# A change to a kernel

A Trainium2 kernel in Tile. Each change is traced through the code before it is run; then its result is given, and at the end why.

## The inputs

From the reference program:

~~~python
D_MODEL = 1024
BATCH = 1
SEQ = 2048
DEPTH = 1
CHUNK = 64
N_LEFT_CHUNKS = 8
A_HEADS = 8
A_HEAD_DIM = 64
A_WIDTH = A_HEADS * A_HEAD_DIM
REL_CLIP = 128
R_HEADS = 8
R_KEY_DIM = 64
R_VAL_DIM = 128
R_QK_WIDTH = R_HEADS * R_KEY_DIM
R_V_WIDTH = R_HEADS * R_VAL_DIM
ROPE_BASE = 10000.0
NORM_EPS = 1e-6
GN_EPS = 1e-5
NEG_INF = -1e30
IN_SPLITS = (A_WIDTH, A_WIDTH, A_WIDTH, A_WIDTH, R_QK_WIDTH, R_QK_WIDTH, R_V_WIDTH, R_V_WIDTH, D_MODEL, D_MODEL)
IN_WIDTH = 4 * A_WIDTH + 2 * R_QK_WIDTH + 2 * R_V_WIDTH + 2 * D_MODEL
kernel_name = "hybrid_chunk_attn_retention_gated"
_drawn_inputs = setup_inputs
def setup_inputs(seed: int = 0) -> dict:
    key = jax.random.key(seed)
    ks = jax.random.split(key, 10)
    x = jax.random.normal(ks[0], (BATCH, SEQ, D_MODEL), jnp.float32)
    norm_gain = 1.0 + 0.01 * jax.random.normal(ks[1], (DEPTH, D_MODEL), jnp.float32)
    w_in = jax.random.normal(ks[2], (DEPTH, D_MODEL, IN_WIDTH), jnp.float32) * D_MODEL ** -0.5
    rel_bias = 0.5 * jax.random.normal(ks[3], (DEPTH, A_HEADS, 2 * REL_CLIP + 1), jnp.float32)
    gn_gain = 1.0 + 0.01 * jax.random.normal(ks[4], (DEPTH, R_V_WIDTH), jnp.float32)
    w_out_attn = jax.random.normal(ks[5], (DEPTH, A_WIDTH, D_MODEL), jnp.float32) * A_WIDTH ** -0.5
    w_out_ret = jax.random.normal(ks[6], (DEPTH, R_V_WIDTH, D_MODEL), jnp.float32) * R_V_WIDTH ** -0.5
    w_out = jax.random.normal(ks[7], (DEPTH, D_MODEL, D_MODEL), jnp.float32) * D_MODEL ** -0.5
    final_gain = 1.0 + 0.01 * jax.random.normal(ks[8], (D_MODEL,), jnp.float32)
    return {"x": x, "norm_gain": norm_gain, "w_in": w_in, "rel_bias": rel_bias,
            "gn_gain": gn_gain, "w_out_attn": w_out_attn, "w_out_ret": w_out_ret,
            "w_out": w_out, "final_gain": final_gain}
def setup_inputs(seed=0):
    import zlib
    import numpy as np
    out = dict(_drawn_inputs(seed))
    spreads = {}
    factors = {'norm_gain': 7.951, 'rel_bias': 5.108, 'gn_gain': 8.0, 'final_gain': 5.996}
    for name, (base, spread) in spreads.items():
        noise = np.random.default_rng([zlib.crc32(name.encode()), seed]).standard_normal(out[name].shape)
        drawn = base * np.exp(spread * noise) if base else spread * noise
        out[name] = __import__('jax').numpy.asarray(drawn.astype(out[name].dtype))
    for name, factor in factors.items():
        out[name] = (out[name] * factor).astype(out[name].dtype)
    return out
~~~

## The kernel

This version passes the check below. Parts that the changes do not touch are left out, as marked.

~~~python
from collections import deque
from contextlib import ExitStack
import numpy as np
import concourse.bass as bass
import concourse.tile as tile
from concourse import mybir
from concourse._compat import with_exitstack
from concourse.masks import make_identity
F32 = mybir.dt.float32
F32R = mybir.dt.float32r
BF16 = mybir.dt.bfloat16
I32 = mybir.dt.int32
AF = mybir.ActivationFunctionType
ALU = mybir.AluOpType
AX = mybir.AxisListType
PSUM = bass.MemoryType.PSUM
DRAM = bass.MemoryType.DRAM
P = 128
SEQ = 2048
DM = 1024
CHUNK = 64
HEADS = 8
HD = 64
DV = 128
B = 512
NB = SEQ // B
T = 256
WIN = 640
ROPE_BASE = 10000.0
NORM_EPS = 1e-6
GN_EPS = 1e-5
MASK = 1e30
RSQRT_MAGIC = 1597463007.0
C_QA, C_KA, C_VA, C_GA = 0, 512, 1024, 1536
C_QR, C_KR, C_VR, C_GR = 2048, 2560, 3072, 4096
C_MA, C_MR = 5120, 6144
AHEAD = 3
PARTS = 8
RAWS = 3
SUMS = 4
CS = 6
E_PROJ = 21
E_ATT = 14
E_RET = 19
E_MRG = 20
PR_BUFS = 4
ATT_FILLS = (1.0, 1.25)
RET_FILLS = (2.7, 3.3)
TR_LATER = 16
KR_LATER = 30
YR_FROM = 2
YR_EVERY = 2
ONE = 31
# ... lines 54 to 72 left out
):
    nc = tc.nc
    gammas = [1.0 - 2.0 ** (-5.0 - h) for h in range(HEADS)]
    const = ctx.enter_context(tc.tile_pool(name="const", bufs=1))
    res = ctx.enter_context(tc.tile_pool(name="res", bufs=1))
    wp = ctx.enter_context(tc.tile_pool(name="wp", bufs=1))
    small = ctx.enter_context(tc.tile_pool(name="small", bufs=4))
    ps_acc = ctx.enter_context(tc.tile_pool(name="ps_acc", bufs=4, space=PSUM))
    dram = ctx.enter_context(tc.tile_pool(name="dram", bufs=1, space=DRAM))
    phase = [None]
    epool, xpool = [None], [None]
    def r32(ap):
        return ap.bitcast(F32)
    def ACC(name):
        return ps_acc.tile([P, 512], F32, tag="acc", name=name)
    def C(name, dt=F32):
        return wp.tile([P, 512], dt, tag="c", bufs=CS, name=name)
    def E(name, dt=F32, shape=(P, 512)):
        return epool[0].tile(list(shape), dt, tag="e", name=name)
    def TR(name):
        return xpool[0].tile([P, 512], F32, tag="tr", name=name)
    def D(name, shape, dt=F32):
        return dram.tile(list(shape), dt, name=name)
    def open_phase(name, e_bufs, tr_bufs=0):
        st = ExitStack()
        phase[0] = st
        epool[0] = st.enter_context(tc.tile_pool(name=f"e_{name}", bufs=e_bufs, reuse_waits="tile"))
        if tr_bufs:
            xpool[0] = st.enter_context(
                tc.tile_pool(name=f"tr_{name}", bufs=tr_bufs, space=PSUM, reuse_waits="tile")
            )
        return st
    class Ordered:
        def __init__(self, engine):
            self.engine = engine
        def __getattr__(self, name):
            op = getattr(self.engine, name)
            def call(*a, **k):
                return tc.keep_in_program_order(op(*a, **k))
            return call
    pe, act, dve, pool = Ordered(nc.tensor), nc.scalar, nc.vector, nc.gpsimd
    dma = nc.sync.dma_start
    ident = const.tile([P, P], F32, name="ident")
    make_identity(nc, ident)
    ng = const.tile([P, 8], F32, name="ng")
    nc.scalar.dma_start(ng, norm_gain.rearrange("o (k p) -> p (o k)", p=P))
    gn = const.tile([P, HEADS], F32, name="gn")
    nc.scalar.dma_start(gn, gn_gain.rearrange("o (k p) -> p (o k)", p=P))
    kdec = const.tile([P, 4, 8], F32, name="kdec")
    nc.scalar.dma_start(kdec, kdecay.rearrange("p (a b) -> p a b", a=4))
    NOH = 2 * ONE + 1
    ohr = const.tile([P, NOH + 32], F32R, name="ohr")
    flip = const.tile([P, P], F32, name="flip")
    nc.scalar.dma_start(flip, onehot[:, NOH + 32:NOH + 32 + P])
    R = [
        [res.tile([P, 4, B], F32R, tag=f"r{m}{n}", name=f"r{m}{n}") for n in range(2)]
# ... lines 129 to 150 left out
    def rsqrt(v, y, tmp, hv):
# ... lines 152 to 161 left out
        for _ in range(3):
            dve.tensor_tensor(tmp, y, y, ALU.mult)
            dve.tensor_tensor(tmp, tmp, hv, ALU.mult)
            dve.scalar_tensor_tensor(y, tmp, 1.5, y, ALU.add, ALU.mult)
    def split(dst_h, dst_l, src, eng=None):
        act.copy(dst_h, src)
        (eng or dve).tensor_tensor(dst_l, src, r32(dst_h), ALU.subtract)
    PRODUCTS = [(0, "b11", "x"), (4, "t2", "y"), (5, "t3", "v"), (1, "b21", "x"),
                (3, "t1", "z"), (2, "t4", "w"), (6, "b22", "z")]
    def to_parts(m, k, t, eng=None):
        split(R[m][0][:, k, :], R[m][1][:, k, :], t, eng)
    steps = [0]
# ... lines 174 to 176 left out
    hooks = {}
    def later(n, fn):
        deferred.append((steps[0] + n, len(deferred), fn))
        deferred.sort(key=lambda e: e[0])
    class Chunk:
        def __init__(self, job, c):
            self.job, self.c = job, c
            self.raw, self.parts, self.b = None, {}, None
            self.ps, self.started, self.done = {}, set(), set()
        def load(self):
            self.raw = []
            for j in range(self.job.kh):
                raw = wp.tile([P, 4, T], F32, tag="raw", bufs=RAWS, name=f"raw_{self.job.name}_{self.c}_{j}")
                dma(raw, self.job.stream(self.c, j))
                self.raw.append(raw)
        def half(self, j, c):
            return self.raw[j][:, :, c * P:(c + 1) * P]
        def make(self, key, src, eng):
            name = f"{self.job.name}_{self.c}_{key}"
            ws = [wp.tile([P, 4, P], F32R, tag="p", bufs=PARTS, name=f"w{i}_{name}") for i in "hl"]
            split(ws[0], ws[1], src, eng)
            self.parts[key] = ws
        def matmuls(self, o, ws, rs, start, stop):
            for k in range(4):
                mm = lambda a, b, first, last: pe.matmul(
                    o, a[:, k, :], b[:, k, :], start=first, stop=last, skip_group_check=True
                )
                mm(ws[0], rs[0], start and k == 0, False)
                mm(ws[0], rs[1], False, False)
                mm(ws[1], rs[0], False, stop and k == 3)
                if k < 3:
                    yield
        def bank(self, name):
            if name not in self.ps:
                self.ps[name] = ACC(f"ps_{self.job.name}_{self.c}_{name}")
            return self.ps[name]
    class Strassen(Chunk):
        def prepare(self, n):
            key = PRODUCTS[n][1]
            if self.b is None and (key[0] == "t" or not self.job.front):
                self.b = {f"b{j + 1}{c + 1}": self.half(j, c) for j in range(2) for c in range(2)}
                for dst, one, two in (("t1", "b12", "b11"), ("t2", "b22", "t1"), ("t3", "b12", "b22"), ("t4", "b21", "t2")):
                    t = wp.tile([P, 4, P], F32, tag="t", bufs=SUMS, name=f"{dst}_{self.job.name}_{self.c}")
                    pool.tensor_tensor(t, self.b[one], self.b[two], ALU.subtract)
                    self.b[dst] = t
            src = self.b[key] if key[0] == "t" else self.half(int(key[1]) - 1, int(key[2]) - 1)
            self.make(n, src, pool if n in self.job.lo_pool else dve)
        def product(self, n):
            job = self.job
            m, _, bank = PRODUCTS[n]
            o = self.bank(bank)
            first = bank not in self.started
            self.started.add(bank)
            yield from self.matmuls(o, self.parts.pop(n), R[m], first, True)
            name = f"{job.name}_{self.c}"
            ps, done = self.ps, self.done
            done.add(n)
            if n == 0:
                self.u2 = C(f"u2_{name}")
                act.copy(self.u2, ps["x"])
            elif n == 1:
                dve.tensor_tensor(self.u2, ps["y"], self.u2, ALU.add)
            elif n == 2:
                self.u3 = C(f"u3_{name}")
                dve.tensor_tensor(self.u3, ps["v"], self.u2, ALU.add)
            elif n == 3:
                job.epilogue(self.c, 0, 0, ps["x"], True)
            elif n == 4:
                c22 = C(f"c22_{name}")
                dve.tensor_tensor(c22, ps["z"], self.u3, ALU.add)
                job.epilogue(self.c, 1, 1, c22, False)
            elif n == 6:
                dve.tensor_tensor(self.u2, ps["z"], self.u2, ALU.add)
                job.epilogue(self.c, 0, 1, self.u2, False)
            if n in (4, 5) and 4 in done and 5 in done:
                dve.tensor_tensor(self.u3, ps["w"], self.u3, ALU.add)
                job.epilogue(self.c, 1, 0, self.u3, False)
    class Plain(Chunk):
        def at(self, n):
            kh = self.job.kh
            return n // (2 * kh), n // kh % 2, n % kh
        def prepare(self, n):
            c, i, j = self.at(n)
            if i == 0:
                self.make((c, j), self.half(j, c), dve)
        def product(self, n):
            job = self.job
            c, i, j = self.at(n)
            ws = self.parts[c, j] if i == 0 else self.parts.pop((c, j))
            if j == 0:
                self.got = job.before(self.c, i, c) if job.before else None
            o = self.bank((c, i))
            yield from self.matmuls(o, ws, R[job.resident[i, j]], j == 0, j == job.kh - 1)
            if j == job.kh - 1:
                job.epilogue(self.c, i, c, o, self.got)
    class Job:
        def __init__(self, name, n, stream, epilogue, lo_pool=(), kh=2, resident=None, before=None, front=0):
            self.name, self.kh, self.stream, self.epilogue = name, kh, stream, epilogue
            self.resident, self.lo_pool, self.before, self.front = resident, lo_pool, before, front
            self.chunks = [(Plain if resident else Strassen)(self, c) for c in range(n)]
            per = 7 if not resident else 4 * kh
            seq = [(c, n) for c in range(n) for n in range(per)]
            if front:
                seq = [(c, n) for c in range(front) for n in (0, 3)]
                seq += [(c, n) for c in range(front) for n in (5, 1, 2, 4, 6)]
                seq += [(c, n) for c in range(front, n) for n in range(7)]
            self.seq = [(self.chunks[c], n) for c, n in seq]
            self.size = 4 * len(self.seq)
    def dense(jobs):
        seq = [(job, ch, n) for job in jobs for ch, n in job.seq]
        order = [ch for job in jobs for ch in job.chunks]
        following = dict(zip(order, order[1:]))
        order[0].load()
        ready = 0
        seen = set()
        for at, (job, ch, n) in enumerate(seq):
            if ch not in seen:
                seen.add(ch)
                if ch in following:
                    following[ch].load()
            while ready < len(seq) and ready <= at + AHEAD:
                seq[ready][1].prepare(seq[ready][2])
                ready += 1
            yield from ch.product(n)
            for fn in hooks.get((job.name, ch.c, n), ()):
                fn()
            yield
    def step():
        steps[0] += 1
        while deferred and deferred[0][0] <= steps[0]:
            deferred.pop(0)[2]()
        try:
            next(stream[0])
        except StopIteration:
            while deferred:
                deferred.pop(0)[2]()
            return False
        return True
    def fill(n):
        credit[0] += n
        while credit[0] >= 1.0 and steps[0] < limit[0] and step():
            credit[0] -= 1.0
        credit[0] = min(credit[0], 1.0)
    def run_to(n):
        while steps[0] < n and step():
            pass
    gain = []
    def normed(toks, name, dve_too=False):
        n = len(toks)
        ss = small.tile([P, n, 2], F32, tag="ss", bufs=2, name=f"ss_{name}")
        rs, tm, hv, sq = (
            small.tile([P, n], F32, tag=f"n{v}", bufs=2, name=f"n{v}_{name}") for v in range(4)
        )
        xs = []
        for t, tok in enumerate(toks):
            xs.append([E(f"x_{name}_{t}_{f}") for f in range(2)])
            for f in range(2):
                dma(xs[t][f], x[0, tok:tok + P, 512 * f:512 * f + 512])
        for t in range(n):
            for f in range(2):
                junk = E(f"junk_{name}_{t}_{f}", BF16)
                if dve_too and f:
                    dve.tensor_tensor_reduce(
                        junk, xs[t][f], xs[t][f], 1.0, 0.0, ALU.mult, ALU.add, ss[:, t, f:f + 1]
                    )
                else:
                    act.activation(junk, xs[t][f], AF.Square, accum_out=ss[:, t, f:f + 1])
        dve.tensor_reduce(sq, ss, AX.X, ALU.add)
        dve.tensor_scalar(sq, sq, 1.0 / DM, NORM_EPS, ALU.mult, ALU.add)
        rsqrt(sq, rs, tm, hv)
        for t in range(n):
            for f in range(2):
                dve.scalar_tensor_tensor(xs[t][f], xs[t][f], rs[:, t:t + 1], gain[f], ALU.mult, ALU.mult)
        return xs
    def turned(src, name):
        ps = TR(f"pst_{name}")
        for k in range(4):
            pe.transpose(ps[:, k * P:(k + 1) * P], src[:, k * P:(k + 1) * P], ident)
        return ps
    def combos(t, a11, a12, a21, a22, name):
        s1, s2, s4 = (E(f"s{n}_{name}") for n in (1, 2, 4))
        pool.tensor_tensor(s1, a21, a22, ALU.add)
        dve.tensor_tensor(a21, a21, a11, ALU.subtract)
        dve.tensor_tensor(s2, s1, a11, ALU.subtract)
        pool.tensor_tensor(s4, a12, s2, ALU.subtract)
        return s1, s2, a21, s4
    def start_up():
        def into(m, t, src, eng=None):
            h, l = (R[m][n][:, :, t * P:(t + 1) * P] for n in range(2))
            split(h, l, src.rearrange("p (k c) -> p k c", k=4), eng)
        kept = []
        for g in range(2):
            xs = normed([(2 * g + t) * P for t in range(2)], f"0_{g}", True)
            for t in range(2):
                a = []
                for j in range(2):
                    ps = turned(xs[t][j], f"0_{g}_{t}_{j}")
                    into(j, 2 * g + t, ps)
                    a.append(E(f"a1{j + 1}_0_{g}_{t}"))
                    act.copy(a[j], ps)
                kept.append(a)
        yield
        for g in range(2):
            xs = normed([B + (2 * g + t) * P for t in range(2)], f"1_{g}", True)
            for tt in range(2):
                t = 2 * g + tt
                a = []
                for j in range(2):
                    ps = turned(xs[tt][j], f"1_{t}_{j}")
                    a.append(E(f"a2{j + 1}_0_{t}"))
                    act.copy(a[j], ps)
                into(2, t, a[1])
                s = combos(t, *kept[t], *a, f"0_{t}")
                for m, src in zip((4, 5, 3, 6), (s[1], s[2], s[0], s[3])):
                    into(m, t, src)
        yield
    def second_half(t):
        a, xs = [], []
        def rows(i):
            xs.extend(normed([(2 + i) * B + t * P], f"s1_{i}_{t}")[0])
        def turn(i):
            for j in range(2):
                ps = turned(xs[2 * i + j], f"s1_{i}_{t}_{j}")
                a.append(E(f"a{i}{j}_s1_{t}"))
                act.copy(a[-1], ps)
        def finish():
            s1, s2, s3, s4 = combos(t, *a, f"s1_{t}")
            for m, src in ((0, a[0]), (1, a[1]), (2, a[3]), (3, s1), (4, s2), (5, s3), (6, s4)):
                dma(
                    cscr[m][:, :, t * P:(t + 1) * P].rearrange("k p c -> p k c"),
                    src.rearrange("p (k c) -> p k c", k=4),
                )
        def go():
            rows(0)
            later(14, lambda: turn(0))
            later(20, lambda: rows(1))
            later(34, lambda: turn(1))
            later(38, finish)
        return go
    def reload(m):
        for k in range(4):
            a = E(f"hl_{m}_{k}")
            dma(a, cscr[m][k])
            to_parts(m, k, a, pool if k == 3 else dve)
    def w_stream(w, cols, n=2):
        def stream(c, j):
            rows = w.shape[1] // n
            return w[0, rows * j:rows * j + rows, cols[c]:cols[c] + T].rearrange("(k p) f -> p k f", p=P)
        return stream
    def plain(src, ps, name):
        if not ps:
            return src
        t = E(name)
        act.copy(t, src)
        return t
    def transposes(src, name):
        tr = TR(name)
        for t in range(4):
            pe.transpose(tr[:, t * P:(t + 1) * P], src[:, t * P:(t + 1) * P], ident)
        return tr
    def halves(t):
        return r32(t).rearrange("p (u n) -> p u n", u=2)
    def ep_qa(cc, b, j, src, ps):
        p = 2 * cc + j
        qh = E(f"qah_{b}_{p}", F32R)
        ql = E(f"qal_{b}_{p}", F32R)
        act.mul(qh, src, -0.125)
        dve.scalar_tensor_tensor(ql, src, -0.125, r32(qh), ALU.mult, ALU.subtract)
        dma(r32(qascr[p][b][:, :, 0, :]), halves(qh))
        dma(r32(qascr[p][b][:, :, 1, :]), halves(ql))
    def ep_ka(cc, b, j, src, ps):
        p = 2 * cc + j
        kh = E(f"kah_{b}_{p}", F32R)
        kl = E(f"kal_{b}_{p}", F32R)
        split(kh, kl, src)
        for i in range(2):
            dma(r32(kascr[2 * p + i][b][0:64, :]), r32(kh[64 * i:64 * i + 64, :]))
            dma(r32(kascr[2 * p + i][b][64:128, :]), r32(kl[64 * i:64 * i + 64, :]))
    def ep_va(cc, b, j, src, ps):
        p = 2 * cc + j
        v = plain(src, ps, f"vat_{b}_{p}")
        def rest():
            tr = transposes(v, f"trva_{b}_{p}")
            pv = tr.rearrange("p (t i d) -> p i t d", t=4, i=2)
            for i in range(2):
                vt = E(f"vat_{b}_{p}_{i}", F32R, (P, 4, P))
                split(vt[:, :, 0:HD], vt[:, :, HD:P], pv[:, i])
                dma(r32(vascr[2 * p + i][b]), r32(vt).rearrange("p t c -> p (t c)"))
        later(TR_LATER, rest)
    def rotary(src, c, s, name):
        xs = E(f"xs_{name}")
        for i in range(4):
            act.copy(xs[32 * i:32 * i + 32], src[32 * (i ^ 1):32 * (i ^ 1) + 32])
        r = E(f"r_{name}")
        dve.tensor_tensor(r, src, c, ALU.mult)
        pool.tensor_tensor(xs, xs, s, ALU.mult)
        dve.tensor_tensor(r, r, xs, ALU.add)
        return r
    tables = {}
    def load_tables(kind, cc, s):
        for i, j in ((0, 0), (1, 1), (1, 0), (0, 1)):
            b, p = 2 * s + i, 2 * cc + j
            key, src = (("k", b), rot_k[:, :, b * B:(b + 1) * B]) if kind == "k" else (
                ("q", p, b), rot_q[:, p, :, b * B:(b + 1) * B])
            if kind == "k" and j != i:
                continue
            tables[key] = [E(f"cs_{kind}_{cc}_{b}_{p}_{n}") for n in range(2)]
            for n in range(2):
                dma(tables[key][n], src[n])
    def ep_kr(cc, b, j, src, ps):
        p = 2 * cc + j
        nm = f"k_{b}_{p}"
# ... lines 489 to 492 left out
        for i in range(2):
            for n, t in enumerate((kh, kl)):
# ... lines 495 to 497 left out
                )
        def rest():
            pk = transposes(r, f"trkr_{b}_{p}")
            kd = E(f"kd_{nm}", shape=(P, 8, HD))
# ... lines 502 to 514 left out
    def ep_qr(cc, b, j, src, ps):
        p = 2 * cc + j
        nm = f"q_{b}_{p}"
        r = rotary(src, *tables["q", p, b], nm)
        qh = E(f"qrh_{nm}", F32R)
        ql = E(f"qrl_{nm}", F32R)
        split(qh, ql, r)
        dma(r32(qrscr[p][b][:, :, 0, :]), halves(qh))
        dma(r32(qrscr[p][b][:, :, 1, :]), halves(ql))
    def ep_vr(cc, b, j, src, ps):
        h = 2 * cc + j
        nm = f"{b}_{h}"
        v = plain(src, ps, f"vrt_{nm}")
        def rest():
            tr = transposes(v, f"trvr_{nm}")
            pv = tr.rearrange("p (t d) -> p t d", t=4)
            sm = small.tile([P, 4], F32, tag="vsum", name=f"vsum_{nm}")
# ... lines 532 to 541 left out
        later(TR_LATER, rest)
    def ep_gate(dst, silu):
        def epilogue(cc, b, j, src, ps):
            nm = f"g_{steps[0]}_{b}_{cc}_{j}"
            g = C(nm) if ps or silu else src
            act.activation(g, src, AF.Tanh, scale=0.5)
            if silu:
                dve.scalar_tensor_tensor(g, g, 1.0, src, ALU.add, ALU.mult)
            dma(dst[2 * cc + j][b], g)
        return epilogue
    def projection(name, s, kinds, lo_pool=(), front=0):
        cols = [col + T * cc for col, _, cc in kinds]
        def epilogue(c, i, j, src, ps):
            kinds[c][1](kinds[c][2], 2 * s + i, j, src, ps)
        for c, (col, _, cc) in enumerate(kinds):
            if col in (C_KR, C_QR):
                hooks[name, c - 1, 4] = [lambda cc=cc, k="k" if col == C_KR else "q": load_tables(k, cc, s)]
        return Job(name, len(kinds), w_stream(w_in, cols), epilogue, lo_pool, front=front)
    QA, KA, VA, KR, QR, VR = (
# ... lines 561 to 564 left out
    QKV = [QA[0], KA[0], KR[0], VA[0], VR[0], QR[0], KA[1], VR[1], KR[1], QA[1], VR[2], QR[1], VA[1], VR[3]]
    GATES = [(C_GA, ep_gate(uascr, True), cc) for cc in range(2)]
# ... lines 567 to 569 left out
    def fill_ya(s, i, m):
        for k in range(4):
            b = 2 * s + i
            a, u = E(f"ya_{k}_{b}"), E(f"yu_{k}_{b}")
            dma(a, oascr[k][b])
            dma(u, uascr[k][b])
            (pool if k % 2 else dve).tensor_tensor(a, a, u, ALU.mult)
            to_parts(m, k, a)
    def finish_yr(h, b):
        a, u = E(f"yr_{h}_{b}"), E(f"yv_{h}_{b}")
        dma(a, orscr[h // 2][b][h % 2])
        dma(u, urscr[h][b])
        dve.scalar_tensor_tensor(a, a, gn[:, h:h + 1], u, ALU.mult, ALU.mult)
        rb = TR(f"rb_{h}_{b}")
        row = NOH + 8 * b + h
        def rest():
            pe.matmul(rb, ohr[:, row:row + 1].broadcast_to([P, P]), rrow, start=True, stop=True)
            dve.tensor_tensor(a, rb, a, ALU.mult)
            dma(yrscr[h][b], a)
        later(8, rest)
    def fill_yr(s, i, j, m):
        for k in range(4):
            h, b = 4 * j + k, 2 * s + i
            a = E(f"yq_{h}_{b}")
            dma(a, yrscr[h][b])
            to_parts(m, k, a)
    def before_ba(s):
        def load(c, i, j):
            d, b = 2 * c + j, 2 * s + i
            g = E(f"ga_{d}_{b}")
            dma(g, mascr[d][b])
            return g
        return load
    def ep_ba(s):
        def epilogue(c, i, j, ps, g):
            dve.scalar_tensor_tensor(g, g, 1.0, ps, ALU.add, ALU.mult)
            dma(tascr[2 * c + j][2 * s + i], g)
        return epilogue
    def before_br(s):
        def load(c, i, j):
            d, b = 2 * c + j, 2 * s + i
            g, ta = E(f"gr_{d}_{b}"), E(f"ta_{d}_{b}")
            dma(g, mrscr[d][b])
            dma(ta, tascr[d][b])
            return g, ta
        return load
    def ep_br(s):
        def epilogue(c, i, j, ps, got):
            g, ta = got
            dve.scalar_tensor_tensor(g, g, 1.0, ps, ALU.add, ALU.mult)
            pool.tensor_tensor(g, g, ta, ALU.add)
            dma(mxscr[2 * s + i][2 * c + j], g)
        return epilogue
    def fill_wo(i, j, m):
        for k in range(4):
            a = E(f"wo_{i}_{j}_{k}")
            row = (4 * j + k) * P
            dma(a, w_out[0, row:row + P, 512 * i:512 * i + 512])
            to_parts(m, k, a)
    def mx_stream(c, j):
        b, u = c // 2, c % 2
        return mxscr[b][4 * j:4 * j + 4, :, T * u:T * u + T].rearrange("k p t -> p k t")
    rows_out = {}
    def before_out(c, i, j):
        t = 2 * c + j
        xr, fg = E(f"xr_{t}_{i}"), E(f"fg_{t}_{i}")
        dma(xr, x[0, t * P:(t + 1) * P, 512 * i:512 * i + 512])
        dma(
            fg, final_gain[512 * i:512 * i + 512].rearrange("(o d) -> o d", o=1).broadcast_to([P, 512]),
        )
        return xr, fg
    def ep_out(c, i, j, src, got):
# ... lines 642 to 644 left out
        if t not in rows_out:
            rows_out[t] = ({}, small.tile([P, 2], F32, tag="fs", bufs=4, name=f"fs_{t}"))
        halves_, fs = rows_out[t]
        halves_[i] = xr, fg
        junk = E(f"jk_{t}_{i}", BF16)
        act.activation(junk, xr, AF.Square, accum_out=fs[:, i:i + 1])
        if len(halves_) < 2:
            return
        ft, fr, tm, hv = (small.tile([P, 1], F32, tag=f"f{n}", bufs=2, name=f"f{n}_{t}") for n in range(4))
# ... lines 654 to 660 left out
    def attention(s, sbp, ps_wide):
        ATT_FILL = ATT_FILLS[s]
        wide = ps_wide.tile([P, 1536], F32, tag="wide", name="wide")
        kts, vts, qts, bts, ptd, ppv, prs = {}, {}, {}, {}, {}, {}, {}
        units = [(h, b, un) for h in range(HEADS) for b in (2 * s, 2 * s + 1) for un in range(2)]
        def load_kv(h, b):
            kts[h, b] = E(f"ka_{h}_{b}", F32R)
            dma(r32(kts[h, b]), r32(kascr[h][b]))
            vts[h, b] = E(f"va_{h}_{b}", F32R, (P, 4, P))
            dma(r32(vts[h, b]).rearrange("p t c -> p (t c)"), r32(vascr[h][b]))
        def load_q(h, b, un):
            q = E(f"qa_{h}_{b}_{un}", F32R, (P, 2, T))
            rows = qascr[h // 2][b][64 * (h % 2):64 * (h % 2) + 64, un]
            for half in range(2):
                dma(r32(q[64 * half:64 * half + 64]), r32(rows))
            qts[h, b, un] = q
        def load_bias(h):
            row = escr[h]
            bt = sbp.tile([P, WIN], F32, tag="bt", bufs=2, name=f"bt_{h}")
            dma(bt, bass.AP(tensor=row.tensor, offset=row.offset, ap=[[1, P], [1, WIN]]))
            bts[h] = bt
        def turn_bias(h):
            bt = bts[h]
            ps = ACC(f"psb_{h}")[:, 0:256]
            pe.matmul(ps, flip, bt[:, 384:640], start=True, stop=True)
            act.copy(bt[:, 384:640], ps)
            pool.memset(bt[0:64, WIN - 64:WIN], MASK)
            pool.memset(bt[64:128, 0:64], MASK)
        def soft(h, b, un, a):
# ... lines 690 to 708 left out
            pr = sbp.tile([P, WIN], F32, tag="pr", bufs=PR_BUFS, name=f"pr_{nm}")
            mn = small.tile([P, 1], F32, tag="mn", name=f"mn_{nm}")
            rsum = small.tile([P, 1], F32, tag="rsum", name=f"rsum_{nm}")
# ... lines 712 to 748 left out
        def product(h, b, un):
            pts = ptd.pop((h, b, un))
            if un == 0:
                ppv[h, b] = ps_wide.tile([P, 512], F32, tag="po", name=f"po_{h}_{b}")
            po = ppv[h, b]
            o = po[:, un * 256:(un + 1) * 256]
            for n, (j, ph, pl) in enumerate(pts):
                k = 2 * un + j if b > 0 else j + 4
                v4 = vts[h, b - 1 + k // 4][:, k % 4, :]
                pe.matmul(o, v4, ph, start=(n == 0), stop=False)
                pe.matmul(o, v4, pl, start=False, stop=(n == len(pts) - 1))
            if un == 1:
                oa = E(f"oa_{h}_{b}")[0:64]
                act.copy(oa, po[64:128])
                dve.tensor_tensor(oa, po[0:64], oa, ALU.add)
                dma(oascr[h // 2][b][64 * (h % 2):64 * (h % 2) + 64], oa)
        load_bias(0)
        if s:
            load_kv(0, 1)
        load_kv(0, 2 * s)
        load_q(0, 2 * s, 0)
        fill(8)
        turn_bias(0)
        fill(4)
        for m in range(len(units) + 2):
            if m < len(units):
                h, b, un = units[m]
                if m + 1 < len(units):
                    h2, b2, un2 = units[m + 1]
                    load_q(h2, b2, un2)
                    if un2 == 0:
                        if s and b2 == 2:
                            load_kv(h2, 1)
                        load_kv(h2, b2)
# ... lines 783 to 797 left out
    def retention(s, ps_ret):
        RET_FILL = RET_FILLS[s]
        ssq = ps_ret.tile([32, 512], F32, tag="ssq", bufs=1, name="ssq")
        state = epool[0].tile([HD, 2, DV], F32, tag="state", bufs=1, name="state")
        sstks = {}
        todo = [(p, st) for p in range(4) for st in range(4 * s, 4 * s + 4)]
        tiles, dms = {}, {}
        begun = [False]
        def load(p, st):
            b, un = st // 2, st % 2
            nm = f"{p}_{st}"
            ks = E(f"kr_{nm}", F32R, (P, 2, T))
            dma(r32(ks), r32(krscr[p][b][un]))
            qs, vs = [], []
            for i in range(2):
                q = E(f"qr_{nm}_{i}", F32R, (P, 2, T))
                for half in range(2):
                    dma(
                        r32(q[64 * half:64 * half + 64]),
                        r32(qrscr[p][b][64 * i:64 * i + 64, un]),
                    )
                qs.append(q)
                v = E(f"vr_{nm}_{i}", F32R, (P, 2, 2 * DV))
                dma(
                    r32(v), r32(vrscr[2 * p + i][b][:, 2 * un:2 * un + 2]).rearrange("p t n d -> p t (n d)")
                )
                vs.append(v)
            kd = E(f"kd_{nm}", F32R, (P, 2, T))
            dma(r32(kd), r32(kdscr[p][b][:, un]))
            tiles[p, st] = ks, qs, vs, kd.rearrange("p i (t c) -> p i t c", t=2)
            if st == 4:
                sstk = epool[0].tile([P, 2, DV], F32R, tag="sstk", bufs=2, name=f"sstk_{p}_{st}")
                dma(r32(sstk).rearrange("p i c -> p (i c)"), r32(skscr[p]))
                sstks[p, 4] = sstk
        def load_masks(p):
            dms[p] = [E(f"dm_{p}_{i}") for i in range(2)]
            for i in range(2):
                dma(dms[p][i], dmask[2 * p + i])
        def scores(p, st, i):
            nm = f"{p}_{st}_{i}"
            ks, qs, _, _ = tiles[p, st]
            sp = ps_ret.tile([P, 512], F32, tag="sr", bufs=2, name=f"sr_{nm}")
            for kk in range(2):
                o = sp[:, kk * T:(kk + 1) * T]
                kcol = ks[:, i, kk * P:(kk + 1) * P]
                pe.matmul(o, kcol, qs[i][:, 0, :], start=True, stop=False)
                pe.matmul(o, kcol, qs[i][:, 1, :], start=False, stop=True)
            sd = E(f"sd_{nm}")
            dve.tensor_tensor(sd, sp, dms[p][i], ALU.mult)
            sh = E(f"sh_{nm}", F32R)
            sl = E(f"sl_{nm}", F32R)
            split(sh, sl, sd)
            return sh, sl
        def update(p, st):
            _, _, vs, kd = tiles[p, st]
            kv = ACC(f"kv_{p}_{st}")
            if st == 4:
                dma(state.rearrange("p i c -> p (i c)"), stscr[p])
            for i in range(2):
                for kk in range(2):
                    pe.matmul(
                        kv[:, i * 256:(i + 1) * 256], kd[:, i, kk, :], vs[i][:, kk, :],
                        start=(kk == 0), stop=(kk == 1),
                    )
            kvv = kv.rearrange("p (i c) -> p i c", i=2)
            for i in range(2):
                if st == 0:
                    act.copy(state[:, i, :], kvv[0:64, i, 0:DV])
                    continue
                dve.scalar_tensor_tensor(
                    state[:, i, :], state[:, i, :], float(gammas[2 * p + i] ** T), kvv[0:64, i, 0:DV],
                    ALU.mult, ALU.add,
                )
            dve.tensor_tensor(state, kvv[0:64, :, DV:2 * DV], state, ALU.add)
            dve.tensor_tensor(state, kvv[64:128, :, 0:DV], state, ALU.add)
            dve.tensor_tensor(state, kvv[64:128, :, DV:2 * DV], state, ALU.add)
            sstk = epool[0].tile([P, 2, DV], F32R, tag="sstk", bufs=2, name=f"sstk_{p}_{st}")
            sstks[p, st + 1] = sstk
            act.copy(sstk[0:64], state)
            dve.tensor_tensor(sstk[64:128], state, r32(sstk[0:64]), ALU.subtract)
            if st == 3:
                dma(stscr[p], state.rearrange("p i c -> p (i c)"))
                dma(r32(skscr[p]), r32(sstk).rearrange("p i c -> p (i c)"))
        def output(p, st, i, parts, ops):
            _, qs, vs, _ = tiles[p, st]
            o = ops[:, i * T:(i + 1) * T]
# ... lines 884 to 894 left out
        def evacuate(p, st, ops):
            b, un = st // 2, st % 2
            nm = f"{p}_{st}"
            oz = E(f"oz_{nm}")
            act.copy(oz, ops)
            dma(
                orscr[p][b][:, :, un * T:(un + 1) * T].rearrange("i p t -> p i t"),
                oz.rearrange("p (i t) -> p i t", i=2),
            )
            o2 = E(f"o2_{nm}")
            pool.tensor_tensor(o2, oz, oz, ALU.mult)
            oh2 = E(f"o2h_{nm}", F32R)
            ol2 = E(f"o2l_{nm}", F32R)
            split(oh2, ol2, o2)
            def sums():
                for i in range(2):
                    r = 8 * b + 2 * p + i
                    for n, t in enumerate((oh2, ol2)):
                        pe.matmul(
                            ssq[:, un * T:(un + 1) * T], ohr[:, ONE - r:ONE - r + 32],
                            t[:, i * T:(i + 1) * T],
                            start=not begun[0], stop=(p == 3 and st == 4 * s + 3 and i == 1 and n == 1),
                            skip_group_check=True,
                        )
                        begun[0] = True
            return sums
        load_masks(0)
        load(*todo[0])
        pend = None
        items = [(p, st, i) for p, st in todo for i in range(2)]
        fill(RET_FILL * 2)
        parts = {items[0]: scores(*items[0])}
        fill(RET_FILL * 2)
        for n, (p, st, i) in enumerate(items):
            if i == 0:
                if (p, st) != todo[-1]:
                    p2, st2 = todo[todo.index((p, st)) + 1]
                    if st2 == 4 * s:
                        load_masks(p2)
                    load(p2, st2)
                ops = ps_ret.tile([P, 512], F32, tag="o", bufs=1, name=f"o_{p}_{st}")
            if n + 1 < len(items):
                parts[items[n + 1]] = scores(*items[n + 1])
            if i == 0 and st < 7:
                update(p, st)
            fill(RET_FILL)
            output(p, st, i, parts.pop((p, st, i)), ops)
            if i == 0 and pend:
                pend()
                pend = None
            if i == 1:
                pend = evacuate(p, st, ops)
                tiles.pop((p, st))
            fill(RET_FILL)
        fill(RET_FILL * 2)
        pend()
        rstd, tmp, hvv, var = (E(f"rt{n}")[0:32] for n in range(4))
        dve.tensor_scalar(var, ssq, 1.0 / DV, GN_EPS, ALU.mult, ALU.add)
        rsqrt(var, rstd, tmp, hvv)
        dve.tensor_copy(rrow[0:32], rstd)
        dve.tensor_tensor(rrow[32:64], rstd, r32(rrow[0:32]), ALU.subtract)
    rrow = const.tile([P, B], F32R, name="rrow")
    st = open_phase("proj0", E_PROJ, 4)
    for f in range(2):
        gain.append(E(f"gain_{f}"))
        nc.scalar.dma_start(
            gain[f], norm_gain[:, 512 * f:512 * f + 512].broadcast_to([P, 512]),
        )
    jobs = [
        projection("p0", 0, QKV, front=2),
        projection("g0", 0, GATES, (2, 5)),
        projection("p1", 1, QKV),
        projection("g1", 1, GATES, (2, 5)),
    ]
    RYA = {(0, 0): 0, (1, 0): 4}
    RYR = {(0, 0): 5, (0, 1): 1, (1, 0): 3, (1, 1): 2}
    RWO = {(0, 0): 6, (0, 1): 0, (1, 0): 4, (1, 1): 5}
# ... lines 972 to 977 left out
    end, at = {}, 0
# ... lines 979 to 981 left out
    def hook(name, c, n, fn):
        hooks.setdefault((name, c, n), []).append(fn)
    def in_resident(n):
        return PRODUCTS[n][0]
    for n in range(7):
        hook("g0", 13, n, lambda n=n: reload(in_resident(n)))
    hook("g1", 13, 0, lambda: fill_ya(0, 0, 0))
    hook("g1", 13, 1, lambda: fill_ya(0, 1, 4))
    for n, (i, j) in enumerate(RYR):
        hook("ba0", n, 0, lambda i=i, j=j: fill_yr(0, i, j, RYR[i, j]))
        hook("ba1", n, 0, lambda i=i, j=j: fill_yr(1, i, j, RYR[i, j]))
    for i in range(2):
        hook("br0", 2 + i, 0, lambda i=i: fill_ya(1, i, RYA[i, 0]))
        hook("br1", 1 + i, 0, lambda i=i: fill_wo(i, 1 - i, RWO[i, 1 - i]))
    hook("br1", 0, 0, lambda: fill_wo(0, 0, 6))
    hook("br1", 3, 4, lambda: fill_wo(1, 1, 5))
    stream = [dense(jobs)]
    for part in start_up():
        if steps[0] == 0:
            run_to(16)
    oh = E("oh", shape=(P, NOH + 32))
    nc.scalar.dma_start(oh, onehot[:, 0:NOH + 32])
    dve.tensor_copy(ohr, oh)
    pool.memset(r32(rrow), 0.0)
    ext = E("ext", shape=(HEADS, 257))
    nc.scalar.dma_start(ext, rel_rev)
    extn = E("extn", shape=(HEADS, 257))
    dve.tensor_scalar(extn, ext, -1.0, None, ALU.mult)
    nc.scalar.dma_start(escr[:, 511:768], extn)
    held = E("held", shape=(HEADS, 511))
    dve.tensor_copy(held, extn[:, 0:1].broadcast_to([HEADS, 511]))
    nc.scalar.dma_start(escr[:, 0:511], held)
    for t in range(4):
        later(60 + 70 * t, second_half(t))
    def heads(s):
        st = open_phase(f"att{s}", E_ATT)
        with tc.tile_pool(name=f"sbp{s}", bufs=1, reuse_waits="tile") as sbp:
            with tc.tile_pool(name=f"ps_wide{s}", bufs=1, space=PSUM, reuse_waits="tile") as ps_wide:
                attention(s, sbp, ps_wide)
        st.close()
        st = open_phase(f"ret{s}", E_RET)
        with tc.tile_pool(name=f"ps_ret{s}", bufs=1, space=PSUM, reuse_waits="tile") as ps_ret:
            retention(s, ps_ret)
        return st
# ... lines 1026 to 1028 left out
    st = heads(0)
# ... lines 1030 to 1032 left out
    st = open_phase("proj1", E_PROJ, 4)
# ... lines 1034 to 1037 left out
    st = heads(1)
# ... lines 1039 to 1041 left out
    st = open_phase("mrg", E_MRG, 4)
# ... lines 1043 to 1047 left out
def _constants():
    half = HD // 2
# ... lines 1050 to 1052 left out
    c = np.tile(cos, (4, 1))
# ... lines 1054 to 1065 left out
    kd = np.tile(kd.transpose(3, 0, 2, 1), (1, 1, 2, 1)).reshape(P, 32)
# ... lines 1067 to 1080 left out
_INS = ["x", "norm_gain", "w_in", "rel_rev", "gn_gain", "w_out_attn", "w_out_ret", "w_out",
        "final_gain", "rot_k", "rot_q", "dmask", "kdecay", "onehot"]
def kernel(**inputs):
# ... lines 1084 to 1090 left out
    for name in _INS:
        a = np.ascontiguousarray(given[name])
        arrays[f"in_{name}_dram"] = a
        args.append(
            nc.dram_tensor(f"in_{name}_dram", a.shape, mybir.dt.from_np(a.dtype), kind="ExternalInput").ap()
        )
    args.append(nc.dram_tensor("out_0_dram", (1, SEQ, DM), F32, kind="ExternalOutput").ap())
# ... lines 1098 to 1102 left out
~~~

## The check

Each version is built for the chip and then run in the instruction-level simulator with its race detector on. The run must end, and the outputs must be finite and agree with the reference within bounds. A version can fail by a data race, a semaphore race, a deadlock, NaN or inf, wrong values, a read of memory that it has not written, or a refusal by the build. The simulator fills memory that was never written with NaN and refuses most reads of bytes that still belong to an earlier tile. Tile gives a tile its slot at its first write; tiles of one tag take their slots in the order in which the code first writes them, while other ready work may be reordered; a deadlock over slots is found when the kernel is built.

## Change 1, to the kernel above

~~~diff
--- before.py
+++ after.py
@@ -37,12 +37,12 @@
 AHEAD = 3
 PARTS = 8
 RAWS = 3
-SUMS = 4
+SUMS = 3
 CS = 6
-E_PROJ = 21
-E_ATT = 14
-E_RET = 19
-E_MRG = 20
+E_PROJ = 22
+E_ATT = 15
+E_RET = 20
+E_MRG = 22
 PR_BUFS = 4
 ATT_FILLS = (1.0, 1.25)
 RET_FILLS = (2.7, 3.3)
@@ -213,12 +213,22 @@
     class Strassen(Chunk):
         def prepare(self, n):
             key = PRODUCTS[n][1]
-            if self.b is None and (key[0] == "t" or not self.job.front):
-                self.b = {f"b{j + 1}{c + 1}": self.half(j, c) for j in range(2) for c in range(2)}
-                for dst, one, two in (("t1", "b12", "b11"), ("t2", "b22", "t1"), ("t3", "b12", "b22"), ("t4", "b21", "t2")):
-                    t = wp.tile([P, 4, P], F32, tag="t", bufs=SUMS, name=f"{dst}_{self.job.name}_{self.c}")
-                    pool.tensor_tensor(t, self.b[one], self.b[two], ALU.subtract)
-                    self.b[dst] = t
+            b = self.b
+            if b is None:
+                b = self.b = {f"b{j + 1}{c + 1}": self.half(j, c) for j in range(2) for c in range(2)}
+            want = []
+            first = self.c < self.job.front
+            if n == (3 if first else 0):
+                want = [("t1", "b12", "b11"), ("t3", "b12", "b22")]
+                if not first:
+                    want[1:1] = [("t2", "b22", "t1")]
+            if key == "t2" and "t2" not in b:
+                want += [("t2", "b22", "t1")]
+            if (key == "t4" if first else n == 3):
+                want += [("t4", "b21", "t2")]
+            for dst, one, two in want:
+                b[dst] = wp.tile([P, 4, P], F32, tag="t", bufs=SUMS, name=f"{dst}_{self.job.name}_{self.c}")
+                pool.tensor_tensor(b[dst], b[one], b[two], ALU.subtract)
             src = self.b[key] if key[0] == "t" else self.half(int(key[1]) - 1, int(key[2]) - 1)
             self.make(n, src, pool if n in self.job.lo_pool else dve)
         def product(self, n):
@@ -278,7 +288,7 @@
             seq = [(c, n) for c in range(n) for n in range(per)]
             if front:
                 seq = [(c, n) for c in range(front) for n in (0, 3)]
-                seq += [(c, n) for c in range(front) for n in (5, 1, 2, 4, 6)]
+                seq += [(c, n) for c in range(front) for n in (1, 2, 4, 5, 6)]
                 seq += [(c, n) for c in range(front, n) for n in range(7)]
             self.seq = [(self.chunks[c], n) for c, n in seq]
             self.size = 4 * len(self.seq)
@@ -286,13 +296,12 @@
         seq = [(job, ch, n) for job in jobs for ch, n in job.seq]
         order = [ch for job in jobs for ch in job.chunks]
         following = dict(zip(order, order[1:]))
-        order[0].load()
         ready = 0
         seen = set()
         for at, (job, ch, n) in enumerate(seq):
             if ch not in seen:
                 seen.add(ch)
-                if ch in following:
+                if ch in following and following[ch].raw is None:
                     following[ch].load()
             while ready < len(seq) and ready <= at + AHEAD:
                 seq[ready][1].prepare(seq[ready][2])
@@ -320,21 +329,23 @@
     def run_to(n):
         while steps[0] < n and step():
             pass
-    gain = []
-    def normed(toks, name, dve_too=False):
-        n = len(toks)
+    gain, junks = [], []
+    def fetched(toks, name, ring=None):
+        xs = []
+        for t, tok in enumerate(toks):
+            xs.append([(ring or E)(f"x_{name}_{t}_{f}") for f in range(2)])
+            for f in range(2):
+                dma(xs[t][f], x[0, tok:tok + P, 512 * f:512 * f + 512])
+        return xs
+    def scaled(xs, name, dve_too=False):
+        n = len(xs)
         ss = small.tile([P, n, 2], F32, tag="ss", bufs=2, name=f"ss_{name}")
         rs, tm, hv, sq = (
             small.tile([P, n], F32, tag=f"n{v}", bufs=2, name=f"n{v}_{name}") for v in range(4)
         )
-        xs = []
-        for t, tok in enumerate(toks):
-            xs.append([E(f"x_{name}_{t}_{f}") for f in range(2)])
-            for f in range(2):
-                dma(xs[t][f], x[0, tok:tok + P, 512 * f:512 * f + 512])
         for t in range(n):
             for f in range(2):
-                junk = E(f"junk_{name}_{t}_{f}", BF16)
+                junk = junks[0].bitcast(BF16)[:, 512 * (dve_too and f):512 * (dve_too and f) + 512]
                 if dve_too and f:
                     dve.tensor_tensor_reduce(
                         junk, xs[t][f], xs[t][f], 1.0, 0.0, ALU.mult, ALU.add, ss[:, t, f:f + 1]
@@ -364,9 +375,18 @@
         def into(m, t, src, eng=None):
             h, l = (R[m][n][:, :, t * P:(t + 1) * P] for n in range(2))
             split(h, l, src.rearrange("p (k c) -> p k c", k=4), eng)
-        kept = []
+        kept, xx = [], []
+        junks.append(E("junk"))
         for g in range(2):
-            xs = normed([(2 * g + t) * P for t in range(2)], f"0_{g}", True)
+            xx.append(fetched([(2 * g + t) * P for t in range(2)], f"0_{g}"))
+        for f in range(2):
+            gain.append(E(f"gain_{f}"))
+            dma(gain[f], norm_gain[:, 512 * f:512 * f + 512].broadcast_to([P, 512]))
+        yield
+        xx.append(fetched([B + t * P for t in range(2)], "1_0", C))
+        yield
+        for g in range(2):
+            xs = scaled(xx[g], f"0_{g}", True)
             for t in range(2):
                 a = []
                 for j in range(2):
@@ -375,9 +395,10 @@
                     a.append(E(f"a1{j + 1}_0_{g}_{t}"))
                     act.copy(a[j], ps)
                 kept.append(a)
+        xx.append(fetched([B + (2 + t) * P for t in range(2)], "1_1"))
         yield
         for g in range(2):
-            xs = normed([B + (2 * g + t) * P for t in range(2)], f"1_{g}", True)
+            xs = scaled(xx[2 + g], f"1_{g}", True)
             for tt in range(2):
                 t = 2 * g + tt
                 a = []
@@ -393,7 +414,7 @@
     def second_half(t):
         a, xs = [], []
         def rows(i):
-            xs.extend(normed([(2 + i) * B + t * P], f"s1_{i}_{t}")[0])
+            xs.extend(scaled(fetched([(2 + i) * B + t * P], f"s1_{i}_{t}"), f"s1_{i}_{t}")[0])
         def turn(i):
             for j in range(2):
                 ps = turned(xs[2 * i + j], f"s1_{i}_{t}_{j}")
@@ -408,10 +429,10 @@
                 )
         def go():
             rows(0)
-            later(14, lambda: turn(0))
-            later(20, lambda: rows(1))
-            later(34, lambda: turn(1))
-            later(38, finish)
+            later(28, lambda: turn(0))
+            later(30, lambda: rows(1))
+            later(58, lambda: turn(1))
+            later(60, finish)
         return go
     def reload(m):
         for k in range(4):
@@ -586,7 +607,7 @@
             pe.matmul(rb, ohr[:, row:row + 1].broadcast_to([P, P]), rrow, start=True, stop=True)
             dve.tensor_tensor(a, rb, a, ALU.mult)
             dma(yrscr[h][b], a)
-        later(8, rest)
+        later(10, rest)
     def fill_yr(s, i, j, m):
         for k in range(4):
             h, b = 4 * j + k, 2 * s + i
@@ -767,9 +788,9 @@
             load_kv(0, 1)
         load_kv(0, 2 * s)
         load_q(0, 2 * s, 0)
-        fill(8)
+        fill(12)
         turn_bias(0)
-        fill(4)
+        fill(6)
         for m in range(len(units) + 2):
             if m < len(units):
                 h, b, un = units[m]
@@ -842,11 +863,10 @@
                 kcol = ks[:, i, kk * P:(kk + 1) * P]
                 pe.matmul(o, kcol, qs[i][:, 0, :], start=True, stop=False)
                 pe.matmul(o, kcol, qs[i][:, 1, :], start=False, stop=True)
-            sd = E(f"sd_{nm}")
-            dve.tensor_tensor(sd, sp, dms[p][i], ALU.mult)
+            dve.tensor_tensor(sp, sp, dms[p][i], ALU.mult)
             sh = E(f"sh_{nm}", F32R)
             sl = E(f"sl_{nm}", F32R)
-            split(sh, sl, sd)
+            split(sh, sl, sp)
             return sh, sl
         def update(p, st):
             _, _, vs, kd = tiles[p, st]
@@ -920,21 +940,17 @@
             return sums
         load_masks(0)
         load(*todo[0])
+        load(*todo[1])
         pend = None
         items = [(p, st, i) for p, st in todo for i in range(2)]
-        fill(RET_FILL * 2)
+        fill(12)
         parts = {items[0]: scores(*items[0])}
+        fill(RET_FILL)
+        parts[items[1]] = scores(*items[1])
         fill(RET_FILL * 2)
         for n, (p, st, i) in enumerate(items):
             if i == 0:
-                if (p, st) != todo[-1]:
-                    p2, st2 = todo[todo.index((p, st)) + 1]
-                    if st2 == 4 * s:
-                        load_masks(p2)
-                    load(p2, st2)
                 ops = ps_ret.tile([P, 512], F32, tag="o", bufs=1, name=f"o_{p}_{st}")
-            if n + 1 < len(items):
-                parts[items[n + 1]] = scores(*items[n + 1])
             if i == 0 and st < 7:
                 update(p, st)
             fill(RET_FILL)
@@ -945,6 +961,13 @@
             if i == 1:
                 pend = evacuate(p, st, ops)
                 tiles.pop((p, st))
+            if n + 2 < len(items):
+                parts[items[n + 2]] = scores(*items[n + 2])
+            if i == 1 and n + 3 < len(items):
+                p2, st2, _ = items[n + 3]
+                if st2 == 4 * s:
+                    load_masks(p2)
+                load(p2, st2)
             fill(RET_FILL)
         fill(RET_FILL * 2)
         pend()
@@ -955,11 +978,6 @@
         dve.tensor_tensor(rrow[32:64], rstd, r32(rrow[0:32]), ALU.subtract)
     rrow = const.tile([P, B], F32R, name="rrow")
     st = open_phase("proj0", E_PROJ, 4)
-    for f in range(2):
-        gain.append(E(f"gain_{f}"))
-        nc.scalar.dma_start(
-            gain[f], norm_gain[:, 512 * f:512 * f + 512].broadcast_to([P, 512]),
-        )
     jobs = [
         projection("p0", 0, QKV, front=2),
         projection("g0", 0, GATES, (2, 5)),
@@ -996,9 +1014,14 @@
     hook("br1", 0, 0, lambda: fill_wo(0, 0, 6))
     hook("br1", 3, 4, lambda: fill_wo(1, 1, 5))
     stream = [dense(jobs)]
-    for part in start_up():
-        if steps[0] == 0:
-            run_to(16)
+    begin = start_up()
+    next(begin)
+    jobs[0].chunks[0].load()
+    next(begin)
+    jobs[0].chunks[1].load()
+    next(begin)
+    run_to(16)
+    next(begin)
     oh = E("oh", shape=(P, NOH + 32))
     nc.scalar.dma_start(oh, onehot[:, 0:NOH + 32])
     dve.tensor_copy(ohr, oh)
@@ -1012,7 +1035,7 @@
     dve.tensor_copy(held, extn[:, 0:1].broadcast_to([HEADS, 511]))
     nc.scalar.dma_start(escr[:, 0:511], held)
     for t in range(4):
-        later(60 + 70 * t, second_half(t))
+        later(40 + 80 * t, second_half(t))
     def heads(s):
         st = open_phase(f"att{s}", E_ATT)
         with tc.tile_pool(name=f"sbp{s}", bufs=1, reuse_waits="tile") as sbp:
~~~

### Trace

1. The hunks, in order.
- Constants: tag `t` drops from 4 to 3 slots; the `e` pools grow by 1, 1, 1 and 2 slots of 2 KiB.
- `Strassen.prepare`: t1..t4 are made at different `n`; tags `t`, `raw`, `p`.
- `Job`: front order `(5, 1, 2, 4, 6)` becomes `(1, 2, 4, 5, 6)`; banks x, y, v, z, w.
- `dense`: the first `load()` goes; later loads are guarded by `raw is None`.
- `normed` splits into `fetched` and `scaled`; one shared `junk` tile, viewed as bf16 [128, 1024].
- `start_up`: x loads move forward, four of them into tag `c`; the `gain` loads move in.
- `second_half`, `finish_yr`, `attention`: delays and fills change.
- `scores`: the mask product is done in place in PSUM tile `sp`; `sd` goes.
- `retention` loop: `load` and `scores` run further ahead.
- Top level: `gain` block removed, `start_up` driven by four `next`, new `later` times.

2. Space. Per partition a `t` slot is 4×128×4 = 2048 bytes, as is an `e` slot. Tags `t` plus `e`, before and after: proj (4+21) and (3+22); att (4+14) and (3+15); ret (4+19) and (3+20); mrg (4+20) and (3+22). Only mrg grows, to 25 slots = 51200 bytes, exactly what proj held in the passing version beside the same permanent pools. No overflow arises here.

3. Tag `t` in an ordinary chunk (`first` false). `PRODUCTS` keys by n: 0 b11, 1 t2, 2 t3, 3 b21, 4 t1, 5 t4, 6 b22. At n=0 `want` is t1, t2, t3: three slots. At n=3 t4 needs a fourth. t3 is read only by `make(2)`, whose parts precede those of n=3, so its slot comes free without t4. The next chunk's t1, t2, t3 follow the release of t2 (after `make(1)` and t4), t1 (after `make(4)`) and t4 (after `make(5)`). Three slots suffice for such chunks, first to last.

4. Tag `t` in the front chunks. `projection("p0", 0, QKV, front=2)` makes `first` true for c=0 and c=1. The sequence is (0,0), (0,3), (1,0), (1,3), (0,1), (0,2), (0,4), (0,5), (0,6), (1,1), and `prepare` is called in that order. Writes of tag `t`:
- (0,3): `n == (3 if first else 0)` gives t1_0 and t3_0, slots 1 and 2.
- (1,3): the same line gives t1_1, slot 3, and t3_1, the fourth tile.
- (0,1): `key == "t2" and "t2" not in b` gives t2_0, the fifth.
- (0,5): t4_0, the sixth; (1,1): t2_1, the seventh.

Can t3_1 get one of the three slots? Each holder in turn:
- t1_0 is read by `("t2", "b22", "t1")` for t2_0. t2_0 is first written after t3_1 in tag order, so t1_0 stays held.
- t1_1 is read by t2_1, later still in tag order. It stays held.
- t3_0 has one reader, `self.make(n, src, ...)` at (0,2), that is `act.copy(dst_h, src)` and the subtract, writing wh and wl of (0,2) in tag `p`.

5. Can `make` of (0,2) run early? Tag `p` is first written in code order: pairs for (0,0), (0,3), (1,0), (1,3), then (0,1), then (0,2). Slots are not the obstacle: the first eight parts are released by the 16 steps of matmuls. The order is. wh of (0,1) is written by `act.copy(ws[0], self.b["t2"])`, which reads t2_0. The chain is then:
- t3_1 needs the slot of t3_0;
- t3_0 is released after wh and wl of (0,2) are written;
- those follow wh and wl of (0,1) in tag `p`;
- those read t2_0;
- t2_0 follows t3_1 in tag `t`.

The chain returns to its start. In the passing code the four sums of chunk 0 were all written at (0,5), into four slots, and their readers needed no later `t` tile; chunk 1's sums came afterwards. Now four tiles are demanded before any is consumable, with three slots. This is a slot deadlock, independent of timing, and the build finds it.

6. Tag `raw`, three slots. `chunks[0].load()` takes two, `chunks[1].load()` one, and raw_1_1 needs raw_0_0 released. Its readers are `make(0,0)` (b11), t1_0 (b12, b11) and t3_0 (b12), all of which get slots. raw_1_1 therefore lands. The removed `order[0].load()` is replaced by the explicit call, and the guard stops a second load of chunk 1. At (1,0) chunk 2 loads, since its `raw` is still None.

7. Front product order. n=1 adds y to `u2`, written at n=0. n=2 writes `u3`. n=4 starts bank z and reads `u3`; n=5 then finds 4 and 5 in `done` and adds w; n=6 accumulates on z with `first` false. Every read has an earlier writer.

8. `start_up`. `junks.append(E("junk"))` and the `gain` loads precede the first `scaled`. The slice start `512 * (dve_too and f)` is 0 or 512 in 1024 bf16 columns: ScalarE writes 0:512, VectorE 512:1024, and nothing reads them. Tag `c` holds four x tiles plus `u2` of chunks 0 and 1, six of `CS = 6`; the x tiles are released by the transposes after `run_to(16)`. Tag `e` once `start_up` resumes after `run_to(16)`: junk and gain 3, `kept` 8, x "1_1" 4, `a` 2, sums 3, making 20 of 22, not counting the four tiles of `ep_qa` and `ep_ka`, which are released by their stores. `xx` has indices 0..3 when `xx[2 + g]` is read. The last `finish` falls at 16+40+240+60 = 356 steps, within p0's 14×28 = 392; the line that closes proj0 is left out.

9. `scores` in place. `dve.tensor_tensor(sp, sp, dms[p][i], ALU.mult)` has one PSUM input and an fp32 write. The Trainium skill, PSUM — Partial Sum Buffer, allows VectorE one tensor input from PSUM and 4-byte writes, and warns that two engines on one bank collide. `split(sh, sl, sp)` has ScalarE read `sp`, then VectorE read `sp` and `r32(sh)`; the read of `sh` orders the second after the first. Both column groups are complete before the product, and the next use of the slot begins with `start=True`.

10. Retention loop, 32 items. n=0: scores of item 2, todo[1], preloaded. n=1: scores of item 3, then load of todo[2], used at n=2. n=5 loads todo[4], with `load_masks` for the new p, before scores of item 8 at n=6. n=27 loads todo[15]; n=29 scores item 31 and loads nothing. Tag `sstk`, two slots: at (p,6,1) the new load joins `sstks[p, 7]`, after `output` has finished with `sstks[p, 6]`; part of `output` is left out. Tag `e` demand at a change of p reaches 6+6+4+4+2 = 22 against 20; the late loads are held until `sums` and `output` of the next item release tiles, and those need no new `e` tile.

11. Weighing. Space, operands and first reads hold on the printed lines. The cycle of steps 4 and 5 across tags `t` and `p` in the two front chunks of p0 is certain on every schedule and is met at build time, before anything in attention or retention. The forecast is a deadlock over slots.

Verdict before the run: it deadlocks (chance of passing: 6 in 100).

### Result

The version deadlocked.

~~~text
DeadlockException: Deadlock detected!
Tile raw_p0_2_0_729 (needed by I-730, InstDMACopy from kernel.py::190) is waiting for a slot of tag 'raw' of pool 'wp' (bufs=3); all of that tag's slots are held by raw_p0_0_1_518, raw_p0_1_0_528, raw_p0_1_1_530.
Tile t3_p0_1_684 (needed by I-685, InstTensorTensor from kernel.py::231) is waiting for a slot of tag 't' of pool 'wp' (bufs=3); all of that tag's slots are held by t1_p0_0_670, t1_p0_1_682, t3_p0_0_672.
If the tiles on a line above must be live at the same time, raise bufs= for their tag or give some of them another tag.
  line 1121, in kernel: with tile.TileContext(nc) as tc:
~~~

## Trying a fix

Steps 4 and 5 found it: `t3_p0_1_684` wants a fourth `t` slot while `t1_p0_0_670`, `t1_p0_1_682` and `t3_p0_0_672` hold all three. `raw_p0_2_0_729` waits in consequence. Chunk 1's first sums must follow chunk 0's; four slots would still leave t2_0 waiting, and chunk 1 needs none earlier.

~~~diff
--- before.py
+++ after.py
@@ -219,5 +219,5 @@
             want = []
             first = self.c < self.job.front
-            if n == (3 if first else 0):
+            if n == ((1 if self.c else 3) if first else 0):
                 want = [("t1", "b12", "b11"), ("t3", "b12", "b22")]
                 if not first:
~~~

Tag `t` now takes t1_0, t3_0, t2_0, then t4_0 in t3_0's slot; t1_1, t3_1 and t2_1 follow at (1,1), after every chunk 0 sum has its readers. raw_0_0 still frees for raw_1_1, and raw_1_0 frees at (1,1). Space is unchanged. The risk is a hidden second fault: `e` slots in proj0, where `second_half` now holds tiles longer beside tables and deferred transposes, or in left-out merge lines. Passing is more likely than not. Chance of passing: 70 in 100.

The patched version passed the check.

The run confirms that the patch cures the fault for the check; the patched version was not run on a chip. Three `t` slots, the new front order and the rest of the change stay. It gives up making chunk 1's t1 and t3 early, beside chunk 0's: they now come at (1,1). The `e` slot risk did not show, but no run tested the retention or `scores` hunks alone.

## Why change 1 failed

The rule comes from the check's description: tiles of one tag are first written in code order, so when every slot is held by a tile with a reader that waits, directly or through the write order of another tag such as `p`, for the tile that wants a slot or for a later one of that tag, no slot comes free. The original kernel was protected by four slots and by making chunk 0's four sums together at (0,5), before any of chunk 1.

On a chip. The build stops while the instructions are being ordered, so no program exists and nothing reaches a chip.

The trace in hindsight. Steps 4 and 5 decided it, and they hold: they named the waiting tile and its three holders. Step 6 is confirmed in that raw_1_1 holds a slot, but it stopped at "chunk 2 loads" and did not see that load stall behind the same cycle. Step 8 rested on the left-out close of proj0. Step 10 rested on the partly left-out `output`, and its count of 22 is loose: it keeps the two old masks, whose last readers, the scores of the old p's last two items, precede `load_masks` in the code, and it omits any `e` tiles taken during `fill`. The patched version differs from the failing one only in a line of `prepare`, so its pass settles those doubts and step 9's in-place PSUM product for the simulator, not for the chip.

To carry over. When a tag's `bufs` is lowered or its tiles are made in another order, list the tag's first writes in code order. At each tile beyond `bufs`, check that some holder's readers need neither that tile nor a later one of that tag, directly or through another tag's write order.
